# A change to a kernel

A Trainium2 kernel in Tile. Each change is traced through the code before it is run; then its result is given, and at the end why.

## The inputs

From the reference program:

~~~python
D_MODEL = 1024
BATCH = 1
SEQ = 1024
DEPTH = 1
CHUNK = 64
D_MIX = D_MODEL
D_MLSTM = D_MIX // 2
D_POOL = D_MIX - D_MLSTM
N_MLSTM_HEADS = 4
HEAD_DIM = D_MLSTM // N_MLSTM_HEADS
POOL_WINDOWS = (2, 4, 8, 16)
N_POOL_GROUPS = len(POOL_WINDOWS)
POOL_GROUP_DIM = D_POOL // N_POOL_GROUPS
CONV_WIDTH = 4
D_FF = 4 * D_MODEL
OFF_Q = 0
OFF_K = OFF_Q + D_MLSTM
OFF_V = OFF_K + D_MLSTM
OFF_G = OFF_V + D_MLSTM
OFF_O = OFF_G + 2 * N_MLSTM_HEADS
OFF_P = OFF_O + D_MLSTM
D_IN = OFF_P + D_POOL
ALPHA = (2.0 * DEPTH) ** 0.25
BETA = (8.0 * DEPTH) ** -0.25
LN_EPS = 1e-5
kernel_name = "hymba_mlstm_multiscale_pool_deepnorm"
_first_inputs = setup_inputs
_narrow_inputs = setup_inputs
~~~

The reference program's inputs, by name, type and shape:

~~~text
x: float32 [1, 1024, 1024]
w_in: float32 [1, 1024, 2568]
b_gate: float32 [1, 8]
w_conv: float32 [1, 4, 1024]
hn_g: float32 [1, 512]
w_pool: float32 [1, 4, 128, 128]
pool_scale: float32 [1, 512]
w_out: float32 [1, 1024, 1024]
ln1_g: float32 [1, 1024]
ln1_b: float32 [1, 1024]
w_ff1: float32 [1, 1024, 4096]
w_ff2: float32 [1, 4096, 1024]
ln2_g: float32 [1, 1024]
ln2_b: float32 [1, 1024]
~~~

## The kernel

This version passes the check below.

~~~python
import math
from contextlib import ExitStack
import concourse.bass as bass
import concourse.tile as tile
from concourse import mybir
from concourse._compat import with_exitstack
from concourse.masks import make_identity
F32 = mybir.dt.float32
F32R = mybir.dt.float32r
I32 = mybir.dt.int32
AF = mybir.ActivationFunctionType
ALU = mybir.AluOpType
P = 128
ALPHA = 2.0 ** 0.25
EPS = 1e-5
NEG = -1.0e30
@with_exitstack
def trunk_layer(ctx: ExitStack, tc: tile.TileContext, x, w_in, b_gate, w_conv, hn_g,
                w_pool, pool_scale, w_out, ln1_g, ln1_b, w_ff1, w_ff2, ln2_g, ln2_b, out):
    nc = tc.nc
    pe, act, dve, pool, sp = nc.tensor, nc.scalar, nc.vector, nc.gpsimd, nc.sync
    x, out = x[0], out[0]
    w_in, b_gate, w_conv, hn_g = w_in[0], b_gate[0:1], w_conv[0], hn_g[0:1]
    w_pool, pool_scale, w_out = w_pool[0], pool_scale[0], w_out[0]
    w_ff1, w_ff2 = w_ff1[0], w_ff2[0]
    S, D = x.shape
    DFF = w_ff1.shape[1]
    KB = D // P
    NH = 4
    HT = 512
    TT = HT // P
    OQ, OK, OV, OO, OP = 0, 512, 1024, 1544, 2056
    const = ctx.enter_context(tc.tile_pool(name="const", bufs=1))
    wp = ctx.enter_context(tc.tile_pool(name="wp", bufs=14))
    rawp = ctx.enter_context(tc.tile_pool(name="rawp", bufs=6))
    zp = ctx.enter_context(tc.tile_pool(name="zp", bufs=8))
    small = ctx.enter_context(tc.tile_pool(name="small", bufs=2))
    ps_mm = ctx.enter_context(tc.tile_pool(name="ps_mm", bufs=4, space=bass.MemoryType.PSUM))
    ps_ml = ctx.enter_context(tc.tile_pool(name="ps_ml", bufs=2, space=bass.MemoryType.PSUM))
    ps_tr = ctx.enter_context(tc.tile_pool(name="ps_tr", bufs=2, space=bass.MemoryType.PSUM))
    dram = ctx.enter_context(tc.tile_pool(name="dram", bufs=2, space=bass.MemoryType.DRAM))
    early = ExitStack()
    bigp = early.enter_context(tc.tile_pool(name="bigp", bufs=42))
    cnt = [0]
    anchor = [None]
    def nm(s):
        cnt[0] += 1
        return f"{s}_{cnt[0]}"
    def big(shape, dt=F32, name="b"):
        return bigp.tile(shape, dt, tag="big", name=nm(name))
    def sml(shape, tag, bufs=2):
        return small.tile(shape, F32, tag=tag, name=nm(tag), bufs=bufs)
    def mmps(shape):
        return ps_mm.tile(shape, F32, tag="mm", name=nm("mm"))
    def mlps(shape):
        return ps_ml.tile(shape, F32, tag="ml", name=nm("ml"))
    def trps(shape):
        return ps_tr.tile(shape, F32, tag="tr", name=nm("tr"))
    def split(hi, lo, src):
        act.copy(hi, src)
        dve.tensor_tensor(lo, src, hi.bitcast(F32), ALU.subtract)
    def after(ins, anchor):
        tc.add_manual_dep(
            ins.ins, anchor.ins.name,
            mybir.DependencyInfo(mybir.DependencyClass.NoSync, mybir.DependencyReason.DATA),
            reason="start of the load")
    def wpiece(src, n, before=None):
        raw = rawp.tile([P, 2, n], F32, tag="raw", name=nm("raw"))
        sp.dma_start(raw, src)
        if before is not None:
            before()
        hi = wp.tile([P, 2, n], F32R, tag="w", name=nm("whi"))
        lo = wp.tile([P, 2, n], F32R, tag="w", name=nm("wlo"))
        split(hi, lo, raw)
        return hi, lo
    def wcols(w, c0, n, lo=0, hi=KB // 2, split_after=None):
        ps = []
        for i in range(lo, hi):
            src = w[2 * i * P:2 * (i + 1) * P, c0:c0 + n].rearrange("(two p) c -> p two c", p=P)
            ps.append(wpiece(src, n, split_after))
        return ps
    def mm3(ps, lh, ll, rh, rl, start, stop, grow=False):
        pe.matmul(ps, lhsT=lh, rhs=rh, start=start, stop=False, skip_group_check=grow)
        pe.matmul(ps, lhsT=lh, rhs=rl, start=False, stop=False, skip_group_check=grow)
        return pe.matmul(ps, lhsT=ll, rhs=rh, start=False, stop=stop, skip_group_check=grow)
    clock = [0]
    tasks = []
    def later(lag, fn):
        tasks.append((clock[0] + lag, len(tasks), fn))
    def tick(n=1):
        for _ in range(n):
            clock[0] += 1
            while True:
                due = [t for t in tasks if t is not None and t[0] <= clock[0]]
                if not due:
                    break
                t = min(due)
                tasks[t[1]] = None
                t[2]()
    ident = const.tile([P, P], F32, name="ident")
    make_identity(nc, ident)
    ones = const.tile([1, P], F32, name="ones")
    pool.memset(ones, 1.0)
    zcol = const.tile([16, 1], F32, name="zcol")
    pool.memset(zcol, 0.0)
    tri = const.tile([P, P], F32, name="tri")
    pool.memset(tri, 1.0)
    pool.affine_select(out=tri, in_=tri, pattern=[[1, P]], compare_op=ALU.is_ge, fill=0.0,
                       base=0, channel_multiplier=-1)
    mask = const.tile([P, P], F32, name="mask")
    pool.memset(mask, 0.0)
    pool.affine_select(out=mask, in_=mask, pattern=[[1, P]], compare_op=ALU.is_ge, fill=NEG,
                       base=0, channel_multiplier=-1)
    rcnt = const.tile([P, 16], F32, name="rcnt")
    for t in range(16):
        pool.memset(rcnt[:, t:t + 1], 1.0 / (t + 1))
    xraw = {}
    def load_x(jp, hc, parts=1):
        raw = rawp.tile([P, 2, 512], F32, tag="raw", name=nm("xraw"))
        n = 2 // parts
        for i in range(0, 2, n):
            sp.dma_start(raw[:, i:i + n, :], x[(2 * jp + i) * P:(2 * jp + i + n) * P, hc * 512:(hc + 1) * 512]
                         .rearrange("(two p) c -> p two c", p=P))
        xraw[jp, hc] = raw
    xT = {}
    def xT_alloc(hf):
        for kb in range(KB):
            if hf == 0:
                t = zp.tile([P, 2, HT], F32R, tag="z", name=nm("xT"))
            elif kb < 3:
                t = wp.tile([P, 2, HT], F32R, tag="w", name=nm("xT"))
            elif kb < 4:
                t = rawp.tile([P, 2, HT], F32R, tag="raw", name=nm("xT"))
            else:
                xT[hf, kb] = (big([P, HT], F32R, "xTh"), big([P, HT], F32R, "xTl"))
                continue
            xT[hf, kb] = (t[:, 0, :], t[:, 1, :])
    def x_transpose(hf, j, hc):
        raw = xraw[hf * 2 + j, hc]
        for kp in range(2 * hc, 2 * hc + 2):
            ps = trps([P, 2, 2, P])
            for b in range(2):
                for a in range(2):
                    kc = (2 * kp + a) % 4
                    pe.transpose(ps[:, a, b, :], raw[:, b, kc * P:(kc + 1) * P], ident)
            for a in range(2):
                hi, lo = xT[hf, 2 * kp + a]
                split(hi[:, 2 * j * P:(2 * j + 2) * P], lo[:, 2 * j * P:(2 * j + 2) * P],
                      ps[:, a].rearrange("p b t -> p (b t)"))
    xT_alloc(0)
    load_x(0, 0, 2)
    load_x(0, 1)
    with tc.manual_schedule(engines={mybir.EngineType.Activation, mybir.EngineType.DVE}):
        w_first = wcols(w_in, OO, 512, 0, 1, split_after=lambda: x_transpose(0, 0, 0))
        w_first += wcols(w_in, OO, 512, 1, 2, split_after=lambda: x_transpose(0, 0, 1))
    w_first += wcols(w_in, OO, 512, 2, 4)
    epsc = const.tile([P, 1], F32, name="epsc")
    pool.memset(epsc, EPS)
    bg = const.tile([P, 8], F32, name="bg")
    hng = big([P, 512], name="hng")
    prow = big([36, P], name="prow")
    pcol = const.tile([P, 36], F32, name="pcol")
    wpl = big([P, 4, P], name="wpl")
    wph, wpll = big([P, 4, P], F32R, "wph"), big([P, 4, P], F32R, "wpll")
    def load_small():
        for t, src in ((hng, hn_g.to_broadcast([P, 512])),
                       (prow[0:32, :], w_conv.rearrange("j (b p) -> (j b) p", p=P)),
                       (prow[32:36, :], pool_scale.rearrange("(b p) -> b p", p=P)),
                       (wpl, w_pool.rearrange("g c d -> c g d")),
                       (bg, b_gate.to_broadcast([P, 8]))):
            after(pool.dma_start(t, src), anchor[0])
    def small_parameters():
        ps = trps([P, 36])
        pe.transpose(ps, prow, ident[:36, :36])
        dve.tensor_copy(pcol, ps)
        split(wph, wpll, wpl)
    qkc = const.tile([P, 8, 3], F32, name="qkc")
    pc = const.tile([P, 4, 15], F32, name="pc")
    pool.memset(qkc, 0.0)
    pool.memset(pc, 0.0)
    mst = const.tile([1, 4], F32, name="mst")
    pool.memset(mst, 0.0)
    og, v1, qT, kT, gt, yTp, yTm = {}, {}, {}, {}, {}, {}, {}
    def o_evac(c, ps):
        if c < TT:
            og[c] = big([P, 512], name="og")
        else:
            if c % 2 == 0:
                og["pair"] = zp.tile([P, 2, 512], F32, tag="z", name=nm("og"))
            og[c] = og["pair"][:, c % 2, :]
        src = ps
        if c >= TT:
            act.copy(og[c], ps)
            src = og[c]
        def gate():
            act.activation(og[c], src, AF.Sigmoid)
            pool.tensor_tensor(og[c], og[c], hng, ALU.mult)
        if c < TT:
            gate()
        else:
            later(6, gate)
    def proj_o(hf):
        w = w_first if hf == 0 else wcols(w_in, OO, 512)
        for jp in range(TT // 2):
            js = (2 * jp, 2 * jp + 1)
            if hf == 0 and jp == 1:
                for hc in range(2):
                    load_x(1, hc)
                    x_transpose(0, 1, hc)
            pss = [mmps([P, 512]) for _ in js]
            for kb in range(KB):
                wh, wl = w[kb // 2]
                for j, ps in zip(js, pss):
                    s = slice(j * P, (j + 1) * P)
                    anchor[0] = mm3(ps, xT[hf, kb][0][:, s], xT[hf, kb][1][:, s],
                                    wh[:, kb % 2, :], wl[:, kb % 2, :], kb == 0, kb == KB - 1)
                if hf == 0 and jp == 0 and kb == 0:
                    load_small()
                if kb == 3:
                    tick()
            for j, ps in zip(js, pss):
                o_evac(hf * TT + j, ps)
            tick()
    def proj_vg(hf):
        w = wcols(w_in, OV, 520)
        gt[hf] = sml([P, TT, 8], "gt")
        for j in range(TT):
            c = hf * TT + j
            s = slice(j * P, (j + 1) * P)
            v1[c] = big([P, 4, 129], name="v1")
            pool.memset(v1[c][:, :, 128:129], 1.0)
            parts = ((0, 256), (256, 264))
            pss = [mmps([P, 264]) for _ in parts]
            for kb in range(KB):
                wh, wl = w[kb // 2]
                for ps, (c0, n) in zip(pss, parts):
                    mm3(ps[:, :n], xT[hf, kb][0][:, s], xT[hf, kb][1][:, s],
                        wh[:, kb % 2, c0:c0 + n], wl[:, kb % 2, c0:c0 + n], kb == 0, kb == KB - 1)
            for part, ps in enumerate(pss):
                act.copy(v1[c][:, 2 * part:2 * part + 2, 0:128],
                         ps[:, 0:256].rearrange("p (h d) -> p h d", d=P))
            dve.tensor_tensor(gt[hf][:, j, :], pss[1][:, 256:264], bg, ALU.add)
            tick()
    def chan_mm(hf, w, cbs):
        pss = [mmps([P, HT]) for _ in cbs]
        for kb in range(KB):
            wh, wl = w[kb // 2]
            for cb, ps in zip(cbs, pss):
                s = slice(cb * P, (cb + 1) * P)
                anchor[0] = mm3(ps, wh[:, kb % 2, s], wl[:, kb % 2, s], xT[hf, kb][0], xT[hf, kb][1],
                                kb == 0, kb == KB - 1)
            if kb == 3:
                tick()
        return pss
    def proj_qk(hf, which, w=None):
        w = w or wcols(w_in, (OQ, OK)[which], 512)
        dst = (qT, kT)[which]
        for j in range(TT):
            c = hf * TT + j
            if hf == 0:
                dst[c] = big([P, 4, P], name="qk")
            else:
                if which == 1:
                    qT["pair", c] = zp.tile([P, 2, 4, P], F32, tag="z", name=nm("qk"))
                dst[c] = qT["pair", c][:, which]
        for cp in (0, 2):
            for cb, ps in zip((cp, cp + 1), chan_mm(hf, w, (cp, cp + 1))):
                b = 4 * which + cb
                u = big([P, HT + 3], name="u")
                dve.tensor_copy(u[:, 0:3], qkc[:, b, :])
                act.copy(u[:, 3:], ps)
                if hf == 0:
                    dve.tensor_copy(qkc[:, b, :], u[:, HT:HT + 3])
                a = big([P, HT], name="cv")
                dve.tensor_scalar(a, u[:, 0:HT], pcol[:, b:b + 1], None, op0=ALU.mult)
                for j in range(1, 4):
                    dve.scalar_tensor_tensor(a, u[:, j:j + HT], pcol[:, 8 * j + b:8 * j + b + 1], a,
                                             op0=ALU.mult, op1=ALU.add)
                for j in range(TT):
                    act.activation(dst[hf * TT + j][:, cb, :], a[:, j * P:(j + 1) * P], AF.Silu)
            tick()
        return w
    def pool_mean(hf, g, ps):
        win = 2 << g
        u = big([P, HT + 15], name="pu")
        pool.tensor_copy(u[:, 0:15], pc[:, g, :])
        act.copy(u[:, 15:], ps)
        if hf == 0:
            pool.tensor_copy(pc[:, g, :], u[:, HT:HT + 15])
        sa = big([P, HT + 15], name="ps")
        dve.tensor_tensor(sa[:, 1:], u[:, 1:], u[:, :HT + 14], ALU.add)
        step = 2
        while step < win:
            sb = big([P, HT + 15], name="ps")
            lo = 2 * step - 1
            dve.tensor_tensor(sb[:, lo:], sa[:, lo:], sa[:, lo - step:HT + 15 - step], ALU.add)
            sa = sb
            step *= 2
        if hf == 0:
            tmp = sml([P, 16], "ptmp", 1)
            pool.tensor_tensor(tmp[:, :win], sa[:, 15:15 + win], rcnt[:, :win], ALU.mult)
            pool.tensor_tensor(tmp[:, :win], tmp[:, :win], u[:, 15:15 + win], ALU.subtract)
        d = sa[:, 15:]
        dve.scalar_tensor_tensor(d, d, 1.0 / win, u[:, 15:], op0=ALU.mult, op1=ALU.subtract)
        if hf == 0:
            pool.tensor_copy(d[:, :win], tmp[:, :win])
        dh, dl = big([P, HT], F32R, "dh"), big([P, HT], F32R, "dl")
        dve.tensor_copy(dh, d)
        dve.tensor_tensor(dl, d, dh.bitcast(F32), ALU.subtract)
        return dh, dl
    def pool_map(hf, g, dh, dl):
        yp = mlps([P, HT])
        mm3(yp, wph[:, g, :], wpll[:, g, :], dh, dl, True, True)
        sc = pcol[:, 32 + g:33 + g]
        yh, yl = big([P, HT], F32R, "yph"), big([P, HT], F32R, "ypl")
        act.activation(yh, yp, AF.Copy, scale=sc)
        dve.scalar_tensor_tensor(yl, yp, sc, yh.bitcast(F32), op0=ALU.mult, op1=ALU.subtract)
        yTp[hf, g] = (yh, yl)
    def proj_p(hf):
        w = wcols(w_in, OP, 512)
        for gp in (0, 2):
            for g, ps in zip((gp, gp + 1), chan_mm(hf, w, (gp, gp + 1))):
                d = pool_mean(hf, g, ps)
                later(4, lambda g=g, d=d: pool_map(hf, g, *d))
            tick()
    G = {}
    def gates_stages(hf):
        g8 = gt[hf]
        iv, fv = g8[:, :, 0:4], g8[:, :, 4:8]
        v3 = lambda t: t.rearrange("p (c h) -> p c h", h=4)
        af, u, lnu, t1 = (sml([P, 16], n) for n in ("g_af", "g_u", "g_ln", "g_t1"))
        lf = sml([P, 16], "g_lf")
        ab = sml([P, 2, 16], "g_ab")
        dve.scalar_tensor_tensor(v3(af), fv, -1.0, fv, op0=ALU.mult, op1=ALU.min)
        act.activation(af, af, AF.Exp)
        dve.tensor_scalar(u, af, 1.0, None, op0=ALU.add)
        act.activation(lnu, u, AF.Ln)
        dve.scalar_tensor_tensor(t1, u, -1.0, af, op0=ALU.add, op1=ALU.subtract)
        dve.reciprocal(u, u)
        dve.tensor_tensor(t1, t1, u, ALU.mult)
        dve.tensor_tensor(t1, lnu, t1, ALU.subtract)
        dve.scalar_tensor_tensor(v3(lf), fv, 0.0, v3(t1), op0=ALU.min, op1=ALU.subtract)
        yield
        pa = trps([P, 16])
        pe.matmul(pa, lhsT=tri, rhs=lf, start=True, stop=True)
        dve.tensor_copy(ab[:, 0, :], pa)
        dve.tensor_tensor(v3(ab[:, 1, :]), iv, v3(ab[:, 0, :]), ALU.subtract)
        yield
        pt = trps([16, 2, P])
        for i in range(2):
            pe.transpose(pt[:, i, :], ab[:, i, :], ident)
        abT = big([16, 2, P], name="g_abT")
        dve.tensor_copy(abT, pt)
        cm = big([16, P], name="g_cm")
        dve.tensor_tensor_scan(cm, zcol.to_broadcast([16, P]), abT[:, 1, :], -3.0e38, op0=ALU.add, op1=ALU.max)
        yield
        pr = trps([1, 2, 16])
        pe.transpose(pr[:, 0, :], abT[:, 0, P - 1:P], ident[:16, :16])
        pe.transpose(pr[:, 1, :], cm[:, P - 1:P], ident[:16, :16])
        row = sml([1, 2, 16], "g_row")
        dve.tensor_copy(row, pr)
        dve.tensor_tensor(row[:, 1, :], row[:, 1, :], row[:, 0, :], ALU.add)
        m = sml([1, 20], "g_m")
        gm = sml([1, 16], "g_gm")
        dve.tensor_copy(m[:, 0:4], mst)
        for c in range(TT):
            s, s2 = slice(4 * c, 4 * c + 4), slice(4 * c + 4, 4 * c + 8)
            dve.tensor_tensor(gm[:, s], row[:, 0, s], m[:, s], ALU.add)
            dve.tensor_tensor(m[:, s2], gm[:, s], row[:, 1, s], ALU.max)
        dve.tensor_copy(mst, m[:, 16:20])
        rr = sml([1, 2, 16], "g_rr")
        dve.tensor_tensor(rr[:, 0, :], row[:, 0, :], m[:, 4:20], ALU.subtract)
        dve.tensor_tensor(rr[:, 1, :], gm, m[:, 4:20], ALU.subtract)
        yield
        pb = trps([P, 2, 16])
        pe.matmul(pb.rearrange("p a b -> p (a b)"), lhsT=ones, rhs=rr.rearrange("p a b -> p (a b)"),
                  start=True, stop=True)
        so, ep = sml([P, 16], "g_so"), sml([P, 16], "g_ep")
        act.activation(so, pb[:, 1, :], AF.Exp)
        dve.tensor_tensor(ep, ab[:, 1, :], pb[:, 0, :], ALU.add)
        act.activation(ep, ep, AF.Exp)
        pm = trps([16, 1])
        pe.transpose(pm, m[:, 0:16], ident[:1, :1])
        mp = sml([16, 1], "g_mp")
        dve.tensor_copy(mp, pm)
        gs = big([16, 2, P], name="g_gs")
        dve.tensor_scalar(gs[:, 0, :], cm, mp, -1.0, op0=ALU.max, op1=ALU.mult)
        act.activation(gs[:, 1, :], gs[:, 0, :], AF.Exp, bias=mp)
        th = big([16, P], name="g_th")
        dve.scalar_tensor_tensor(th, gs[:, 0, :], 0.5 * math.log(P), abT[:, 0, :],
                                 op0=ALU.add, op1=ALU.subtract)
        act.activation(th, th, AF.Exp)
        yield
        pth = trps([P, 16])
        pe.transpose(pth, th, ident[:16, :16])
        thr = sml([P, 16], "g_thr")
        dve.tensor_copy(thr, pth)
        dr = dram.tile([2, 16, P], F32, tag="bounce", name=nm("bounce"))
        act.dma_start(dr.rearrange("a r t -> r a t"), gs)
        G[hf] = dict(so=so, ep=ep, b=ab, thr=thr, dr=dr)
    def gates(hf):
        st = gates_stages(hf)
        for lag in (0, 2, 3, 5, 6, 8):
            later(lag, lambda: next(st, None))
    def rsqrt_eps(v, n):
        w, y, t = (sml([P, n], f"r{n}_{i}") for i in "wyt")
        dve.tensor_scalar(w, v, EPS, None, op0=ALU.add)
        dve.tensor_scalar(y.bitcast(I32), w.bitcast(I32), 1, None, op0=ALU.logical_shift_right)
        dve.tensor_scalar(y.bitcast(I32), y.bitcast(I32), -1, 0x5F3759DF, op0=ALU.mult, op1=ALU.add)
        dve.tensor_scalar(w, w, -0.5, None, op0=ALU.mult)
        for _ in range(3):
            if n == 1:
                dve.scalar_tensor_tensor(t, y, y, w, op0=ALU.mult, op1=ALU.mult)
            else:
                dve.tensor_tensor(t, y, y, ALU.mult)
                dve.tensor_tensor(t, t, w, ALU.mult)
            dve.scalar_tensor_tensor(y, t, 1.5, y, op0=ALU.add, op1=ALU.mult)
        return y
    C = big([P, 4, 129], name="C")
    def mlstm_stages(c):
        hf, j = divmod(c, TT)
        g = G[hf]
        last = c == S // P - 1
        ng = big([P, 4, P], name="ng")
        si = big([P, 4, P], name="si") if c else None
        for i, t in ((0, ng), (1, si))[:2 if c else 1]:
            src = g["dr"][i, 4 * j:4 * j + 4, :]
            sp.dma_start(t.rearrange("p h t -> p (h t)"),
                         src.rearrange("h t -> (h t)").unsqueeze(0).to_broadcast([P, 512]))
        pool.tensor_tensor(ng, ng, mask.unsqueeze(1).to_broadcast([P, 4, P]), ALU.add)
        for h in range(4):
            act.activation(ng[:, h, :], ng[:, h, :], AF.Exp, bias=g["b"][:, 1, 4 * j + h:4 * j + h + 1])
        yield
        q, k, v = qT[c], kT[c], v1[c]
        ps = mlps([P, 4, P])
        for h in range(4):
            pe.matmul(ps[:, h, :], lhsT=k[:, h, :], rhs=q[:, h, :], start=True, stop=True)
        dve.tensor_tensor(ng, ng, ps, ALU.mult)
        if c:
            pool.tensor_tensor(si, si, q, ALU.mult)
        if not last:
            pk = trps([P, 4, P])
            for h in range(4):
                pe.transpose(pk[:, h, :], k[:, h, :], ident)
            kt = big([P, 4, P], name="kt")
            act.copy(kt, pk)
            vs = big([P, 4, 129], name="vs")
            pool.tensor_tensor(vs, v, g["ep"][:, 4 * j:4 * j + 4].unsqueeze(2).to_broadcast([P, 4, 129]),
                               ALU.mult)
        yield
        o = big([P, 4, 129], name="o")
        for hp in range(2):
            po = mlps([P, 2, 129])
            for i in range(2):
                h = 2 * hp + i
                if c:
                    pe.matmul(po[:, i, :], lhsT=si[:, h, :], rhs=C[:, h, :], start=True, stop=False)
                pe.matmul(po[:, i, :], lhsT=ng[:, h, :], rhs=v[:, h, :], start=(c == 0), stop=True)
            act.copy(o[:, 2 * hp:2 * hp + 2, :], po)
        if not last:
            for hp in range(2):
                pcl = mlps([P, 2, 129])
                for i in range(2):
                    h = 2 * hp + i
                    pe.matmul(pcl[:, i, :], lhsT=kt[:, h, :], rhs=vs[:, h, :], start=True, stop=True)
                if c == 0:
                    dve.tensor_copy(C[:, 2 * hp:2 * hp + 2, :], pcl)
                else:
                    for i in range(2):
                        h = 2 * hp + i
                        dve.scalar_tensor_tensor(C[:, h, :], C[:, h, :],
                                                 g["so"][:, 4 * j + h:4 * j + h + 1], pcl[:, i, :],
                                                 op0=ALU.mult, op1=ALU.add)
        r, st, mv, w = sml([P, 4], "n_r"), sml([P, 4, 6], "n_st"), sml([P, 4, 2], "n_mv"), sml([P, 4], "n_w")
        den = o[:, :, 128]
        dve.scalar_tensor_tensor(r, den, -1.0, den, op0=ALU.mult, op1=ALU.max)
        dve.tensor_tensor(r, r, g["thr"][:, 4 * j:4 * j + 4], ALU.max)
        dve.reciprocal(r, r)
        for h in range(4):
            dve.bn_stats(st[:, h, :], o[:, h, 0:128])
            dve.bn_aggr(mv[:, h, :], st[:, h, :])
        dve.tensor_tensor(w, mv[:, :, 1], r, ALU.mult)
        dve.tensor_tensor(w, w, r, ALU.mult)
        w = rsqrt_eps(w, 4)
        dve.tensor_tensor(w, w, r, ALU.mult)
        y = big([P, 4, P], name="y")
        for h in range(4):
            dve.tensor_scalar(y[:, h, :], o[:, h, 0:128], mv[:, h, 0:1], w[:, h:h + 1],
                              op0=ALU.subtract, op1=ALU.mult)
        dve.tensor_tensor(y.rearrange("p h d -> p (h d)"), y.rearrange("p h d -> p (h d)"), og[c], ALU.mult)
        yield
        pt = trps([P, 4, P])
        for h in range(4):
            pe.transpose(pt[:, h, :], y[:, h, :], ident)
        yh, yl = big([P, 4, P], F32R, "ymh"), big([P, 4, P], F32R, "yml")
        split(yh, yl, pt)
        yTm[c] = (yh, yl)
    def mlstm(hf):
        for i in range(TT):
            st = mlstm_stages(hf * TT + i)
            for lag in (max(2 * i - 2, 0), 2 * i + (i == 0), 2 * i + 2, min(2 * i + 5, 10)):
                later(lag, lambda st=st: next(st, None))
    def ln_stats(t, n, tag):
        return sml([P, n, 2, 6], f"{tag}_st{n}"), sml([P, n, 2], f"{tag}_mv{n}")
    def ln_rsqrt(v, n):
        s, w, t = (sml([P, n], f"l{n}_{i}") for i in "swt")
        act.activation(s, v, AF.Sqrt, bias=epsc)
        dve.tensor_scalar(w, v, EPS, -0.5, op0=ALU.add, op1=ALU.mult)
        dve.reciprocal(s, s)
        if n == 1:
            dve.scalar_tensor_tensor(t, s, s, w, op0=ALU.mult, op1=ALU.mult)
        else:
            dve.tensor_tensor(t, s, s, ALU.mult)
            dve.tensor_tensor(t, t, w, ALU.mult)
        dve.scalar_tensor_tensor(s, t, 1.5, s, op0=ALU.add, op1=ALU.mult)
        return s
    def ln_apply(zt, mv, i, r, gs, b):
        shift = sml([P, 1], "l_sh", 4)
        dve.scalar_tensor_tensor(shift, mv[:, i, 0:1], -1.0, r, op0=ALU.mult, op1=ALU.mult)
        act.activation(zt, zt, AF.Identity, scale=r, bias=shift)
        if len(gs) == 1:
            dve.tensor_tensor(zt, zt, gs[0], ALU.mult)
        else:
            for e in range(2):
                dve.tensor_tensor(zt[:, e, :], zt[:, e, :], gs[e], ALU.mult)
        pool.dma_start(zt.rearrange("p e c -> p (e c)"), b.to_broadcast([P, 1024]), accum_op=ALU.add)
    z = {}
    zt, ln1 = {}, {}
    def out_proj(e, gs):
        w = wcols(w_out, e * 512, 512)
        if e == 1:
            first_weights()
        for cp in range(0, S // P, 2):
            xr = rawp.tile([P, 2, 512], F32, tag="raw", name=nm("xres"))
            sp.dma_start(xr, x[cp * P:(cp + 2) * P, e * 512:(e + 1) * 512].rearrange("(two p) c -> p two c", p=P))
            pss = [mmps([P, 512]) for _ in range(2)]
            for n, kb in enumerate((4, 5, 6, 7, 0, 1, 2, 3)):
                wh, wl = w[kb // 2]
                for c, ps in zip((cp, cp + 1), pss):
                    hf, j = divmod(c, TT)
                    if kb >= 4:
                        lh, ll = (t[:, j * P:(j + 1) * P] for t in yTp[hf, kb - 4])
                    else:
                        lh, ll = (t[:, kb, :] for t in yTm[c])
                    mm3(ps, lh, ll, wh[:, kb % 2, :], wl[:, kb % 2, :], n == 0, n == KB - 1)
                if n == 3:
                    tick()
            if e == 0:
                ln1[cp] = (small.tile([P, 2, 2, 6], F32, tag="l1_st", name=nm("l1_st"), bufs=4),
                           sml([P, 2, 2], "l1_mv"))
            st, mv = ln1[cp]
            for i, ps in enumerate(pss):
                c = cp + i
                if e == 0:
                    zt[c] = zp.tile([P, 2, 512], F32, tag="z", name=nm("z"))
                    for d in range(2):
                        z[c, d] = zt[c][:, d, :]
                dve.scalar_tensor_tensor(z[c, e], xr[:, i, :], ALPHA, ps, op0=ALU.mult, op1=ALU.add)
                dve.bn_stats(st[:, i, e, :], z[c, e])
            if e == 1:
                for i in range(2):
                    dve.bn_aggr(mv[:, i, :], st[:, i])
                late = cp % TT == 2
                if late:
                    for i, d in ((0, 0), (0, 1), (1, 0), (1, 1)):
                        zs = z[cp + i, d]
                        dve.scalar_tensor_tensor(zs, zs, mv[:, i, 0:1], gs[d], op0=ALU.subtract, op1=ALU.mult)
                r = ln_rsqrt(mv[:, :, 1], 2)
                for i in range(2):
                    if late:
                        for d in range(2):
                            zs = z[cp + i, d]
                            dve.scalar_tensor_tensor(zs, zs, r[:, i:i + 1], gs[2 + d], op0=ALU.mult, op1=ALU.add)
                    else:
                        ln_apply(zt[cp + i], mv, i, r[:, i:i + 1], gs[:2], ln1_b)
            if e == 1 and cp % TT == 2:
                x1_later(cp // TT)
            tick()
    xq = {}
    def x1_transpose(hf, kbs, alloc):
        for kb in kbs:
            if kb % 2 == 0:
                xq[kb // 4, hf, kb % 4 // 2] = alloc()
            t = xq[kb // 4, hf, kb % 4 // 2]
            ps = trps([P, TT, P])
            for j in range(TT):
                pe.transpose(ps[:, j, :], z[hf * TT + j, kb // 4][:, (kb % 4) * P:(kb % 4 + 1) * P], ident)
            act.copy(t[:, kb % 2, :], ps.rearrange("p j t -> p (j t)"))
    def x_second(j):
        for hc in range(2):
            load_x(2 + j, hc)
        if j == 0:
            xT_alloc(1)
        later(1, lambda: x_transpose(1, j, 0))
        later(1, lambda: x_transpose(1, j, 1))
    def rawt(name):
        return rawp.tile([P, 2, 512], F32, tag="raw", name=nm(name))
    def x1_later(hf):
        if hf == 0:
            for i, lag in enumerate((3, 3, 4, 4)):
                later(lag, lambda i=i: x1_transpose(0, (2 * i, 2 * i + 1), lambda: rawt("x1")))
            later(4, first_tokens)
            later(5, lambda: first_weights(2))
    def quad(name="q"):
        return fq.tile([P, 2, 512], F32, tag="q", name=nm(name))
    def opnd(t):
        hi = wp.tile([P, 2, 512], F32R, tag="w", name=nm("oh"))
        lo = wp.tile([P, 2, 512], F32R, tag="w", name=nm("ol"))
        split(hi, lo, t)
        return hi, lo
    NR = DFF // 1024
    C2 = range(2)
    flip = [0]
    def aux():
        flip[0] ^= 1
        return (mlps, trps)[flip[0]]([P, 512])
    banks = [lambda: mmps([P, 512]), aux]
    def product(L, R, ps, first, outer="k"):
        steps = [(p, kk) for p in C2 for kk in C2]
        its = [(s, m) for s in steps for m in range(4)] if outer == "k" else \
            [(s, m) for m in range(4) for s in steps]
        for (p, kk), m in its:
            s = slice(m * P, (m + 1) * P)
            anchor[0] = mm3(ps[m], L[p][0][:, kk, s], L[p][1][:, kk, s], R[p][0][:, kk, :], R[p][1][:, kk, :],
                            first and p == 0 and kk == 0, p == 1 and kk == 1, not first)
    WQ1 = {1: ((0, 0),), 7: ((0, 0), (1, 0)), 5: ((1, 0), (1, 1)), 6: ((1, 0), (1, 1), (0, 0)),
           3: ((1, 0), (1, 1), (0, 0), (0, 1)), 2: ((0, 1),), 4: ((1, 1),)}
    WQ2 = {1: ((0, 0),), 5: ((0, 0), (0, 1)), 6: ((0, 0), (0, 1), (1, 1)),
           4: ((0, 0), (0, 1), (1, 1), (1, 0)), 3: ((1, 1),), 7: ((1, 1), (0, 1)), 2: ((1, 0),)}
    def w_source(r, ph, q, p):
        if ph == 0:
            f, k = q
            return w_ff1[k * 512 + p * 256:k * 512 + (p + 1) * 256,
                         r * 1024 + f * 512:r * 1024 + (f + 1) * 512].rearrange("(two p) c -> p two c", p=P)
        f, d = q
        r0 = r * 1024 + f * 512 + p * 256
        return w_ff2[r0:r0 + 256, d * 512:(d + 1) * 512].rearrange("(two p) c -> p two c", p=P)
    grown = {}
    def weights(r, ph, i):
        parts = (WQ1, WQ2)[ph][i]
        for p in C2:
            t, have = grown.pop((r, ph, parts[:-1], p), (None, 0)) if len(parts) > 1 else (None, 0)
            if t is None:
                t = quad("w")
                sp.dma_start(t, w_source(r, ph, parts[0], p))
                have = 1
            for q in parts[have:]:
                pool.dma_start(t, w_source(r, ph, q, p), accum_op=ALU.add)
            grown[r, ph, parts, p] = (t, len(parts))
    def operands(r, ph, i):
        return [opnd(grown[r, ph, (WQ1, WQ2)[ph][i], p][0]) for p in C2]
    ORDER = ((1, 5, 6, 3, 7, 2, 4), (1, 2, 5, 6, 3, 7, 4))
    CHAIN = {1: 0, 6: 0, 7: 0, 4: 0, 2: 1, 5: 1, 3: 1}
    FIRST = (1, 2, 5)
    jobs = [(r, ph, i) for r in range(NR) for ph in C2
            for i in ORDER[(r, ph) in ((0, 0), (NR - 1, 1))]]
    xs = {}
    xt = {}
    XSRC = {1: (0, 0), 2: (1, 0), 6: (0, 0), 5: "t1", 7: (0, 1), 3: (1, 1), 4: (1, 0)}
    def x_sums(i, p):
        b11, b12, b21, b22 = (xq.get((k, t, p)) for k in C2 for t in C2)
        if i == 5:
            xt[p] = rawt("xt")
            dve.tensor_tensor(xt[p], b11, b12, ALU.subtract)
        elif i == 6:
            dve.scalar_tensor_tensor(b11, xt[p], -1.0, b22, op0=ALU.mult, op1=ALU.subtract)
        elif i == 7:
            dve.tensor_tensor(b12, b22, b12, ALU.subtract)
        elif i == 4:
            dve.scalar_tensor_tensor(b21, b11, -1.0, b21, op0=ALU.mult, op1=ALU.subtract)
    def x_right(r, i):
        res = []
        for p in C2:
            if r == 0:
                x_sums(i, p)
                t = xt[p] if i == 5 else xq[(*XSRC[i], p)]
                res.append(opnd(t))
                d = dram.tile([P, 2, 512], F32, tag=f"xs{i}{p}", name=nm("xs"), bufs=1)
                pool.dma_start(d, t)
                xs[i, p] = d
            else:
                t = rawt("xs")
                after(sp.dma_start(t, xs[i, p]), anchor[0])
                res.append(opnd(t))
        return res
    H = {}
    def h_left(i):
        res = []
        for p in C2:
            if i == 5:
                H["s", p] = quad("hs")
                dve.tensor_tensor(H["s", p], H[1, 0, p], H[1, 1, p], ALU.subtract)
                dve.tensor_tensor(H[1, 0, p], H[0, 0, p], H[1, 0, p], ALU.subtract)
            elif i == 6:
                dve.tensor_tensor(H[0, 0, p], H["s", p], H[0, 0, p], ALU.subtract)
            elif i == 3:
                dve.tensor_tensor(H["s", p], H[0, 0, p], H[0, 1, p], ALU.add)
            key = {1: (0, 0), 5: "s", 6: (0, 0), 3: "s", 7: (1, 0), 2: (0, 1), 4: (1, 1)}[i]
            res.append(opnd(H["s", p] if key == "s" else H[(*key, p)]))
        return res
    firsts = {}
    def first_weights(i=1):
        firsts[i] = []
        for p in C2:
            t = rawt("w")
            sp.dma_start(t, w_source(0, 0, WQ1[i][0], p))
            firsts[i].append(opnd(t))
    def first_tokens():
        firsts["x"] = x_right(0, 1)
    def prep(n):
        r, ph, i = jobs[n]
        if n == 0:
            L, R = firsts[1], firsts["x"]
        elif n == 1:
            L, R = firsts[2], x_right(r, i)
        elif ph == 0:
            L, R = operands(r, ph, i), x_right(r, i)
        else:
            L, R = h_left(i), operands(r, ph, i)
        k = n + 1 + (n == 0)
        if n != 1 and k < len(jobs):
            weights(*jobs[k])
        return L, R
    def evict1(i, ps):
        for m in range(4):
            p, mm = divmod(m, 2)
            if i in (1, 6, 5):
                key = {1: (0, 0), 6: (1, 0), 5: (1, 1)}[i]
                if mm == 0:
                    H[(*key, p)] = quad("h")
                act.copy(H[(*key, p)][:, mm, :], ps[m])
            elif i in (2, 7, 3):
                t = H[(*{2: (0, 0), 7: (1, 1), 3: (1, 0)}[i], p)]
                dve.tensor_tensor(t[:, mm, :], t[:, mm, :], ps[m], ALU.add)
                if mm:
                    dve.scalar_tensor_tensor(t, t, 0.0, t, op0=ALU.min if i == 7 else ALU.max, op1=ALU.mult)
            else:
                if mm == 0:
                    H[0, 1, p] = quad("h")
                t = H[0, 1, p]
                act.activation(t[:, mm, :], ps[m], AF.Relu, scale=-1.0)
                if mm:
                    dve.tensor_tensor(t, t, t, ALU.mult)
    def evict2(i, ps, r):
        t, d, sign = {1: (0, 0, 1), 2: (0, 0, 1), 6: (0, 1, -1), 3: (0, 1, 1), 5: (1, 1, 1), 7: (1, 1, -1),
                      4: (1, 0, 1)}[i]
        op = ALU.add if sign == 1 else ALU.subtract
        final = r == NR - 1 and i in (2, 3, 7, 4)
        for j in range(4):
            c = t * 4 + j
            zs = z[c, d]
            if final:
                if c not in ln2:
                    ln2[c] = sml([P, 8], "l2_sum", 8)
                dve.scalar_tensor_tensor(zs, ps[j], float(sign), zs, op0=ALU.mult, op1=ALU.add,
                                         accum_out=ln2[c][:, d:d + 1])
                if i in (3, 4):
                    finish(c)
            elif r == 0 and i in (1, 6, 5, 4):
                dve.scalar_tensor_tensor(zs, zs, ALPHA, ps[j], op0=ALU.mult, op1=op)
            else:
                dve.tensor_tensor(zs, zs, ps[j], op)
    ln2, gb2 = {}, []
    def finish(c):
        q = ln2[c]
        neg, ss, s, w, u, shift = (q[:, k:k + 1] for k in range(2, 8))
        zf, (g, b) = zt[c], gb2
        dve.tensor_scalar(neg, q[:, 0:1], q[:, 1:2], -1.0 / 1024, op0=ALU.add, op1=ALU.mult)
        act.activation(quad("sq"), zf, AF.Square, bias=neg, accum_out=ss)
        if c >= 5:
            dve.scalar_tensor_tensor(zf, zf, neg, g, op0=ALU.add, op1=ALU.mult)
        act.activation(s, ss, AF.Sqrt, bias=epsc, scale=1.0 / 1024)
        dve.tensor_scalar(w, ss, -0.5 / 1024, -0.5 * EPS, op0=ALU.mult, op1=ALU.add)
        dve.reciprocal(s, s)
        dve.scalar_tensor_tensor(u, s, s, w, op0=ALU.mult, op1=ALU.mult)
        dve.scalar_tensor_tensor(s, u, 1.5, s, op0=ALU.add, op1=ALU.mult)
        if c < 5:
            dve.tensor_tensor(shift, neg, s, ALU.mult)
            act.activation(zf, zf, AF.Identity, scale=s, bias=shift)
            dve.tensor_tensor(zf, zf, g, ALU.mult)
            pool.dma_start(zf, b, accum_op=ALU.add)
            sp.dma_start(out[c * P:(c + 1) * P, :], zf.rearrange("p e c -> p (e c)"))
            return
        for e in C2:
            dve.scalar_tensor_tensor(z[c, e], z[c, e], s, b[:, e, :], op0=ALU.mult, op1=ALU.add)
            (act if c == 7 else pool if c == 5 else sp).dma_start(out[c * P:(c + 1) * P, e * 512:(e + 1) * 512], z[c, e])
    proj_o(0)
    small_parameters()
    proj_p(0)
    proj_vg(0)
    gates(0)
    later(1, lambda: x_second(0))
    later(3, lambda: x_second(1))
    proj_qk(0, 0)
    w_k = proj_qk(0, 1)
    proj_qk(1, 1, w_k)
    later(1, lambda: mlstm(0))
    proj_vg(1)
    gates(1)
    proj_o(1)
    proj_qk(1, 0)
    later(1, lambda: mlstm(1))
    proj_p(1)
    gs1 = [big([P, 512], name="lngb") for _ in range(4)]
    for e in range(4):
        src = (ln1_g, ln1_b)[e // 2][0:1, e % 2 * 512:(e % 2 + 1) * 512]
        after(pool.dma_start(gs1[e], src.to_broadcast([P, 512])), anchor[0])
    out_proj(0, gs1)
    out_proj(1, gs1)
    early.close()
    fq = ctx.enter_context(tc.tile_pool(name="fq", bufs=21, reuse_waits="tile"))
    ready = prep(0)
    open_ps = {}
    for n, (r, ph, i) in enumerate(jobs):
        L, R = ready
        if n == 1:
            x1_transpose(1, range(KB), lambda: quad("x1"))
        if n + 1 < len(jobs):
            ready = prep(n + 1)
        which = CHAIN[i]
        if i in FIRST:
            open_ps[which] = [banks[which ^ ph]() for _ in range(4)]
        ps = open_ps[which]
        if (r, ph, i) == (NR - 1, 1, 5):
            for v in (ln2_g, ln2_b):
                t = quad("lngb")
                after(pool.dma_start(t.rearrange("p e c -> p (e c)"), v.to_broadcast([P, 1024])), anchor[0])
                gb2.append(t)
        fin = r == NR - 1 and ph == 1 and i in (2, 3, 7, 4)
        product(L, R, ps, i in FIRST, "m" if fin else "k")
        if ph == 0:
            evict1(i, ps)
        else:
            evict2(i, ps, r)
_INS = ["x", "w_in", "b_gate", "w_conv", "hn_g", "w_pool", "pool_scale", "w_out",
        "ln1_g", "ln1_b", "w_ff1", "w_ff2", "ln2_g", "ln2_b"]
def kernel(**inputs):
    import numpy as _np
    import concourse.bacc as _bacc
    from concourse.bass_utils import run_bass_kernel_spmd as _run
    nc = _bacc.Bacc("TRN2", target_bir_lowering=False, num_devices=1)
    arrays, args = {}, []
    for name in _INS:
        a = _np.ascontiguousarray(inputs[name])
        arrays[f"in_{name}_dram"] = a
        args.append(nc.dram_tensor(f"in_{name}_dram", a.shape, mybir.dt.from_np(a.dtype),
                                   kind="ExternalInput").ap())
    shape = tuple(inputs["x"].shape)
    args.append(nc.dram_tensor("out_0_dram", shape, F32, kind="ExternalOutput").ap())
    with tile.TileContext(nc) as tc:
        trunk_layer(tc, *args)
    r = _run(nc, [arrays], core_ids=[0])
    return r.results[0]["out_0_dram"]
~~~

## The check

Each version is built for the chip and then run in the instruction-level simulator with its race detector on. The run must end, and the outputs must be finite and agree with the reference within bounds. A version can fail by a data race, a semaphore race, a deadlock, NaN or inf, wrong values, a read of memory that it has not written, or a refusal by the build. The simulator fills memory that was never written with NaN and refuses most reads of bytes that still belong to an earlier tile. Tile gives a tile its slot at its first write; tiles of one tag take their slots in the order in which the code first writes them, while other ready work may be reordered; a deadlock over slots is found when the kernel is built.

## Change 1, to the kernel above

~~~diff
--- before.py
+++ after.py
@@ -40,7 +40,8 @@
     ps_tr = ctx.enter_context(tc.tile_pool(name="ps_tr", bufs=2, space=bass.MemoryType.PSUM))
     dram = ctx.enter_context(tc.tile_pool(name="dram", bufs=2, space=bass.MemoryType.DRAM))
     early = ExitStack()
-    bigp = early.enter_context(tc.tile_pool(name="bigp", bufs=42))
+    bigp = early.enter_context(tc.tile_pool(name="bigp", bufs=38))
+    gsp = early.enter_context(tc.tile_pool(name="gsp", bufs=1))
     cnt = [0]
     anchor = [None]
     def nm(s):
@@ -577,14 +578,16 @@
                 x1_later(cp // TT)
             tick()
     xq = {}
-    def x1_transpose(hf, kbs, alloc):
+    def x1_transpose(hf, kbs, alloc, start=None):
         for kb in kbs:
             if kb % 2 == 0:
                 xq[kb // 4, hf, kb % 4 // 2] = alloc()
             t = xq[kb // 4, hf, kb % 4 // 2]
             ps = trps([P, TT, P])
             for j in range(TT):
-                pe.transpose(ps[:, j, :], z[hf * TT + j, kb // 4][:, (kb % 4) * P:(kb % 4 + 1) * P], ident)
+                t0 = pe.transpose(ps[:, j, :], z[hf * TT + j, kb // 4][:, (kb % 4) * P:(kb % 4 + 1) * P], ident)
+                if start is not None:
+                    after(t0, start)
             act.copy(t[:, kb % 2, :], ps.rearrange("p j t -> p (j t)"))
     def x_second(j):
         for hc in range(2):
@@ -615,10 +618,10 @@
         flip[0] ^= 1
         return (mlps, trps)[flip[0]]([P, 512])
     banks = [lambda: mmps([P, 512]), aux]
-    def product(L, R, ps, first, outer="k"):
+    def product(L, R, ps, first, outer="k", ms=range(4)):
         steps = [(p, kk) for p in C2 for kk in C2]
-        its = [(s, m) for s in steps for m in range(4)] if outer == "k" else \
-            [(s, m) for m in range(4) for s in steps]
+        its = [(s, m) for s in steps for m in ms] if outer == "k" else \
+            [(s, m) for m in ms for s in steps]
         for (p, kk), m in its:
             s = slice(m * P, (m + 1) * P)
             anchor[0] = mm3(ps[m], L[p][0][:, kk, s], L[p][1][:, kk, s], R[p][0][:, kk, :], R[p][1][:, kk, :],
@@ -636,13 +639,15 @@
         r0 = r * 1024 + f * 512 + p * 256
         return w_ff2[r0:r0 + 256, d * 512:(d + 1) * 512].rearrange("(two p) c -> p two c", p=P)
     grown = {}
-    def weights(r, ph, i):
+    def weights(r, ph, i, hold):
         parts = (WQ1, WQ2)[ph][i]
         for p in C2:
             t, have = grown.pop((r, ph, parts[:-1], p), (None, 0)) if len(parts) > 1 else (None, 0)
             if t is None:
                 t = quad("w")
-                sp.dma_start(t, w_source(r, ph, parts[0], p))
+                load = sp.dma_start(t, w_source(r, ph, parts[0], p))
+                if hold:
+                    after(load, anchor[0])
                 have = 1
             for q in parts[have:]:
                 pool.dma_start(t, w_source(r, ph, q, p), accum_op=ALU.add)
@@ -719,7 +724,7 @@
             L, R = h_left(i), operands(r, ph, i)
         k = n + 1 + (n == 0)
         if n != 1 and k < len(jobs):
-            weights(*jobs[k])
+            weights(*jobs[k], n > 0)
         return L, R
     def evict1(i, ps):
         for m in range(4):
@@ -801,7 +806,7 @@
     proj_qk(1, 0)
     later(1, lambda: mlstm(1))
     proj_p(1)
-    gs1 = [big([P, 512], name="lngb") for _ in range(4)]
+    gs1 = [gsp.tile([P, 512], F32, name=f"lngb{e}") for e in range(4)]
     for e in range(4):
         src = (ln1_g, ln1_b)[e // 2][0:1, e % 2 * 512:(e % 2 + 1) * 512]
         after(pool.dma_start(gs1[e], src.to_broadcast([P, 512])), anchor[0])
@@ -813,9 +818,7 @@
     open_ps = {}
     for n, (r, ph, i) in enumerate(jobs):
         L, R = ready
-        if n == 1:
-            x1_transpose(1, range(KB), lambda: quad("x1"))
-        if n + 1 < len(jobs):
+        if n + 1 < len(jobs) and n != 1:
             ready = prep(n + 1)
         which = CHAIN[i]
         if i in FIRST:
@@ -827,7 +830,13 @@
                 after(pool.dma_start(t.rearrange("p e c -> p (e c)"), v.to_broadcast([P, 1024])), anchor[0])
                 gb2.append(t)
         fin = r == NR - 1 and ph == 1 and i in (2, 3, 7, 4)
-        product(L, R, ps, i in FIRST, "m" if fin else "k")
+        if n == 1:
+            product(L, R, ps, True, "k", (0, 2))
+            x1_transpose(1, range(KB), lambda: quad("x1"), anchor[0])
+            ready = prep(2)
+            product(L, R, ps, True, "k", (1, 3))
+        else:
+            product(L, R, ps, i in FIRST, "m" if fin else "k")
         if ph == 0:
             evict1(i, ps)
         else:
~~~

### Trace

1. Hunks in order.
- `bigp` goes from 42 to 38 slots of tag "big"; a new SBUF pool `gsp` has bufs=1.
- `x1_transpose` gains `start`, a NoSync edge on each transpose; it still takes `trps` tiles (tag "tr", 2 banks).
- `product` gains `ms`, the subset of the four PSUM tiles to be worked on.
- `weights` gains `hold`, an edge from its first load to `anchor[0]`; `prep` passes `n > 0`.
- `gs1` moves from "big" to `gsp`, under names lngb0 to lngb3.
- In the job loop, for n == 1, the transposes and `prep(2)` move from before the product to between its halves `(0, 2)` and `(1, 3)`.

2. Space. The largest "big" tile is `HT + 15` = 527 fp32, 2108 bytes. Four slots fewer free at least 8432 bytes, and `gsp` takes 4 × 2048 = 8192. SBUF use does not grow. `fq` needs 21 × 4096 = 86016 bytes after `early.close()`; the closed pools give back at least 38 × 2108 + 8192 = 88296. No shortage.

3. `gsp` names. With bufs=1, four tiles under one tag would share one slot. `name=f"lngb{e}"` differs per tile, and `const` uses the same form of call with only a name. Whether the tag follows the name is not printed; left open, not needed for the verdict. Each tile is written by its `pool.dma_start` before `out_proj` reads it.

4. Are 38 "big" slots enough before `gs1` exists? The tick clock gives the emission order: proj_o(0) 0–4, proj_p(0) 4–8, proj_vg(0) 8–12, proj_qk(0,0) 12–16, proj_qk(0,1) 16–20, proj_qk(1,1) 20–24, proj_vg(1) 24–28. Held when proj_vg(1) begins: hng, wph, wpll (3); og 0–3 (7); yTp of half 0, two per group (15); v1 0–3 (19); qT 0–3 (23); kT 0–3 (27); xT of half 1 for kb 4–7, two each (35).

5. First trips of proj_vg(1). j=0 writes v1[4] (36). Tick 25 runs `mlstm(0)`: chunk 0 writes ng0 (37), chunk 1 writes ng1 and si1 (39). In emission order that is already over 38, but later work may run ahead. ng0 needs only `ps` and the two `po` matmuls, and tag "ml" has two slots: `ps` is freed by the multiply, so both `po` tiles fit. ng0 can therefore go, leaving 38. No stop there.

6. j=1 writes v1[5]. qT[0] ends with chunk 0's `ps` matmul, and kT[0] with the `pk` transposes, so both can be freed: 36, then v1[5] makes 37. Tick 26 runs chunk 0's second stage: `kt` makes 38, and `vs` would be the 39th. Recount at `vs`: 3 + og 4 + yTp 8 + v1 0–3 4 + qT 1–3 3 + kT 1–3 3 + xT 8 + v1[4], v1[5] 2 + ng1, si1 2 + kt 1 = 38, all full.

7. Can any of the 38 be released without `vs`?
- v1[0] is read by `vs` itself, and `kt` waits for `pcl`, whose matmul reads `vs`.
- ng1 and si1 wait for chunk 1's `po`, which reads `C`, a "big" tile first written from `pcl`.
- qT[1] and kT[1] wait for chunk 1's `ps`, which in "ml" order stands behind both `pcl` tiles.
- og[0] waits for `y`, a later "big" tile. The other q, k and v tiles belong to later chunks.
- hng and xT wait for proj_o(1) and proj_p(1). Their "mm" banks stand behind proj_vg(1) trips 2 and 3, which evict to v1[6] and v1[7], "big" tiles behind `vs`.
- wph, wpll and yTp are wanted by proj_p(1)'s maps and by out_proj.

Nothing can be released, so there is a cycle over slots. With 42 slots the same place takes 39 and goes on.

8. The job loop, taken separately. Jobs 0, 1, 2 of round 0 are i = 1, 2, 5. Job 1 has `CHAIN[2]` = 1 and ph 0, so its tiles come from `banks[1]`, which is `aux`. `flip` starts at 0 and job 0 uses `mmps`, so the four calls give `trps`, `mlps`, `trps`, `mlps`: ps[0] and ps[2] are "tr", ps[1] and ps[3] are "ml".

9. `product(L, R, ps, True, "k", (0, 2))` first writes ps[0] and ps[2], which takes both "tr" slots. Then `x1_transpose(1, ...)` asks for eight more "tr" tiles. When are the first two freed? Chain 1 is opened by i=2 and goes on through i=5 and i=3 in the same `open_ps[1]`; their last read is `evict1(3, ps)`.

10. Job 2 (i=5) needs `x_right(0, 5)`, whose `x_sums` computes `b11 - b12` with b12 = xq[0, 1, p], written by exactly these transposes of half 1. The transposes wait for "tr", "tr" waits for jobs i=5 and i=3, and i=5 waits for the transposes. This cycle is also closed on every schedule, since first writes of one tag keep code order. Before the change the transposes stood ahead of the `aux` tiles' first writes.

11. Does the split product harm the sums? Each m has its own tile, and `first and p == 0 and kk == 0` is evaluated for each m, so start is given once per tile. Job 1 evicts only after both halves. Sums are sound.

12. `start=anchor[0]` is the last matmul of the first half, earlier in code than the transposes, so that edge points backwards. `hold` likewise points at an already issued matmul; for prep(2), called from job 1, it is the first half's. These edges alone close no cycle. The transposes' operands keep their memory and dtype.

13. Weighing. Two slot cycles were found: "big" with 38 slots at `vs` of chunk 0, where 39 tiles must be live, and "tr" in job 1, where ps[0] and ps[2] hold both slots while the half-1 transposes need them. Both hold on every schedule and are of the kind found when the kernel is built, before any value is computed. The "big" one comes first in code. If the tag of `gsp` were shared, that would add one more slot fault of the same sort. The forecast is a deadlock over slots.

Verdict before the run: it deadlocks (chance of passing: 2 in 100).

### Result

The version deadlocked.

~~~text
DeadlockException: Deadlock detected!
Tile wlo_253_1531 (needed by I-1533, InstTensorTensor from kernel.py::62) is waiting for a slot of tag 'w' of pool 'wp' (bufs=14); all of that tag's slots are held by whi_190_1148, whi_193_1154, whi_196_1160, whi_199_1166, whi_249_1524, whi_252_1530, wlo_191_1149, wlo_194_1155, wlo_197_1161, wlo_200_1167, wlo_250_1525, xT_153_921, xT_154_922, xT_155_923.
Tile raw_305_1892 (needed by I-1893, InstDMACopy from kernel.py::70) is waiting for a slot of tag 'raw' of pool 'rawp' (bufs=6); all of that tag's slots are held by raw_251_1528, raw_254_1534, raw_257_1540, raw_299_1880, raw_302_1886, xT_156_924.
Tile cv_215_1262 (needed by I-1263, InstTensorScalarPtr from kernel.py::276) is waiting for a slot of tag 'big' of pool 'bigp' (bufs=38); all of that tag's slots are held by g_abT_177_1052, g_cm_178_1054, hng_27_200, og_35_268, og_36_271, og_45_364, og_46_367, qk_139_872, qk_140_873, qk_141_874, qk_142_875, qk_201_1170, qk_202_1171, qk_203_1172, qk_204_1173, u_214_1258, v1_103_596, v1_112_667, v1_115_722, v1_124_793, wph_30_204, wpll_31_205, xTh_157_925, xTh_159_927, xTh_161_929, xTh_163_931, xTl_158_926, xTl_160_928, xTl_162_930, xTl_164_932, yph_107_655, yph_110_663, yph_119_781, yph_122_789 [cut]
Tile mm_242_1448 (needed by I-1450, InstMatmult from kernel.py::84) is waiting for a slot of tag 'mm' of pool 'ps_mm' (bufs=4); all of that tag's slots are held by mm_223_1288, mm_224_1289, mm_236_1374, mm_237_1375.
If the tiles on a line above must be live at the same time, raise bufs= for their tag or give some of them another tag.
  line 859, in kernel: with tile.TileContext(nc) as tc:
~~~

## Trying a fix

The `big` line has 38 holders, although it ends in [cut]: `hng`, `wph`, `wpll`, four `og`, eight `yph`/`ypl` (likely, past the cut), four `v1`, eight `qk`, eight `xT`, `g_abT`, `g_cm`, `u_214`. `cv_215`, in `proj_qk(0, 1)`, is the 39th. The gate tiles wait for `gs` and `th`, written later under that tag, so `bufs=38` closes a cycle, earlier than step 6. Step 6's `vs` also needs 39. After it, `v1[6]` and `o` of chunk 0 find `kt` and `vs` still held. A repair can remove tiles from this tag without taking more SBUF. The four `gsp` slots idle until `proj_p(1)` ends. `og` 0 to 3 have the same shape and end before that, so they fit there.

~~~diff
--- before.py
+++ after.py
@@ -185,5 +185,5 @@
     def o_evac(c, ps):
         if c < TT:
-            og[c] = big([P, 512], name="og")
+            og[c] = gsp.tile([P, 512], F32, tag=f"lngb{c}", name=nm("og"))
         else:
             if c % 2 == 0:
@@ -807,5 +807,5 @@
     later(1, lambda: mlstm(1))
     proj_p(1)
-    gs1 = [gsp.tile([P, 512], F32, name=f"lngb{e}") for e in range(4)]
+    gs1 = [gsp.tile([P, 512], F32, tag=f"lngb{e}", name=f"lngb{e}") for e in range(4)]
     for e in range(4):
         src = (ln1_g, ln1_b)[e // 2][0:1, e % 2 * 512:(e % 2 + 1) * 512]
~~~

The counts fall to 35 at `cv_215` and at `o` of chunk 0, under 38, and no pool grows. Each `lngb` load waits only for one `og`, last read by that chunk's `y`. In job 1, i=5 is in `FIRST` and opens new tiles, so `evict1(2, ps)` frees both "tr" slots; the second half uses "ml" and can run ahead of the waiting transposes. That reordering and a miscounted later peak are the remaining risks, which look moderate. Chance of passing: 80 in 100.

The patched version passed the check.

The pass confirms that taking the four `og` tiles out of "big" cures the fault; the patched version was not run on a chip. The message lacks one slot. The `ypl` holders were guessed from the code. "waits only for one `og`" omits the `anchor[0]` edge. The change gives up `gsp` slots kept for `gs1` alone.

## Why change 1 failed

The rule is the stated one: slots go at first write, in code order within a tag. At each first write a tag therefore needs one slot more than the number of its earlier tiles that cannot be released until that write has its slot, whether their last readers wait for it directly or through other tiles. `bufs=42` protected these lines in the passing kernel. The stuck lines for "w", "raw" and "mm" are likely consequences.

On a chip. The build stops while the instructions are being ordered, so no program exists and nothing reaches a chip.

The trace in hindsight. The forecast was right, but by the wrong place: the pool and 39 against 38 are correct, the tile is not.

Step 4 decided it; its 35 is right, yet it counted only from `proj_vg(1)`. Step 13, "`vs` of chunk 0": the stop is earlier, at `cv_215`. The cycle at `vs` in steps 6 and 7 was not run.

Step 9, "goes on through i=5 and i=3 in the same `open_ps[1]`": false. `FIRST = (1, 2, 5)` gives i=5 new tiles, so `evict1(2, ps)` frees job 1's banks. Step 10, "closed on every schedule", falls with it; the patched version keeps those lines and passes. So does the "tr" half of step 13's "Both hold on every schedule".

Step 3's doubt stays open here: the patched version gives each `gs1` tile its own `tag`. Step 12 stands.

To carry over. When a change lowers the `bufs` of a tag, go through the first writes of that tag in code order from the earliest, and at each count the tiles whose last readers must wait for that write, directly or through other tiles. `bufs` must exceed every one of these counts.
